# A change to a kernel

A Trainium2 kernel in Tile. Each change is traced through the code before it is run; then its result is given, and at the end why.

## The inputs

From the reference program:

~~~python
D_MODEL = 1024
BATCH = 1
SEQ = 512
DEPTH = 2
CTX_LEN = 256
GRID_W = 64
HEAD_DIM = 64
N_MOD = 9
D_FF = 2816
EPS = 1e-6
NEG_INF = -1e30
NA_HEADS = 4
NA_WIN_H_MAX = 8
NA_WIN_W = 16
NA_QCB = 16
NA_KCB = 32
NA_WIDTH = NA_HEADS * HEAD_DIM
POOL_WINDOWS = (2, 4, 8, 16)
POOL_GROUPS = 4
POOL_WIDTH = 256
POOL_GC = POOL_WIDTH // POOL_GROUPS
GQA_Q_HEADS = 8
GQA_KV_HEADS = 2
GQA_GROUP = GQA_Q_HEADS // GQA_KV_HEADS
GQA_QB = 128
GQA_Q_WIDTH = GQA_Q_HEADS * HEAD_DIM
GQA_KV_WIDTH = GQA_KV_HEADS * HEAD_DIM
ROPE_THETA = 10000.0
OFF_A_Q = 0
OFF_A_K = OFF_A_Q + NA_WIDTH
OFF_A_V = OFF_A_K + NA_WIDTH
OFF_B_U = OFF_A_V + NA_WIDTH
OFF_C_Q = OFF_B_U + POOL_WIDTH
OFF_C_K = OFF_C_Q + GQA_Q_WIDTH
OFF_C_V = OFF_C_K + GQA_KV_WIDTH
D_IN = OFF_C_V + GQA_KV_WIDTH
D_MIX = NA_WIDTH + POOL_WIDTH + GQA_Q_WIDTH
DEPTH_2 = 1
D_ATTN = D_MODEL // 2
N_HEADS = D_ATTN // HEAD_DIM
DILATED_GROUPS = ((128, 1), (512, 4), (2048, 16))
N_GROUPS = len(DILATED_GROUPS)
HYENA_ORDER = 2
def setup_inputs(seed=0):
    out = dict(first_inputs(seed))
    for name, value in second_inputs(seed + 1).items():
        if name != "x":
            out[name + "_2"] = value
    return out
def setup_inputs(seed=0):
    import zlib
    import numpy as np
    out = dict(_drawn_inputs(seed))
    spreads = {}
    factors = {'na_rpb': 8.0,
     'q_norm_g': 8.0,
     'k_norm_g': 8.0,
     'b_ada_2': 22.942,
     'b_in_2': 46.972,
     'conv_b_2': 54.204,
     'filt_freq_2': 5.054,
     'filt_bias_2': 5.985,
     'b_out_2': 8.0,
     'ln_b_2': 5.916}
    for name, (base, spread) in spreads.items():
        noise = np.random.default_rng([zlib.crc32(name.encode()), seed]).standard_normal(out[name].shape)
        drawn = base * np.exp(spread * noise) if base else spread * noise
        out[name] = __import__('jax').numpy.asarray(drawn.astype(out[name].dtype))
    for name, factor in factors.items():
        out[name] = (out[name] * factor).astype(out[name].dtype)
    return out
~~~

## The kernel

This version passes the check below. Parts that the changes do not touch are left out, as marked.

~~~python
import math
from contextlib import ExitStack, nullcontext
from itertools import chain
import numpy as np
import concourse.bass as bass
import concourse.tile as tile
from concourse import mybir
F32 = mybir.dt.float32
F32R = mybir.dt.float32r
I32 = mybir.dt.int32
AF = mybir.ActivationFunctionType
OP = mybir.AluOpType
AX = mybir.AxisListType
PSUM = bass.MemoryType.PSUM
DRAM = bass.MemoryType.DRAM
D = 1024
NX, NCTX = 512, 256
NT = NX + NCTX
KB = 8
# ... lines 20 to 22 left out
EPS = 1e-6
# ... lines 24 to 33 left out
class Net:
# ... lines 35 to 39 left out
        if self._dump is not None and name in self._dump:
            self.nc.sync.dma_start(self._dump[name], ap)
    def setup(self):
        tc, nc, a, es = self.tc, self.nc, self.a, self.es
        self.cp = es.enter_context(tc.tile_pool(name="cp", bufs=1))
# ... lines 45 to 61 left out
        nc.vector.memset(self.eps, EPS)
# ... lines 63 to 65 left out
        for i, n in enumerate(("c", "c_ctx")):
# ... lines 67 to 74 left out
        self.sqacc = cp.tile([128, NT], F32, name="sqacc")
# ... lines 76 to 91 left out
    def ada(self, n):
        nc, a = self.nc, self.a
        if n < 18:
            src, v = a["w_ada"][n // 9][:, (n % 9) * D:(n % 9 + 1) * D], slice(0, 2 if n < 14 else 1)
            boff = VEC["b_ada"] + 8 * n
        else:
            src, v = a["w_ada_2"][0][:, (n - 18) * D:(n - 17) * D], slice(2, 3)
            boff = VEC["b_ada_2"] + 8 * (n - 18)
        src = src.rearrange("(k p) c -> p k c", p=128)
        vs = range(3)[v]
        acc = self.dp and [self.dp.tile([128, 1024], F32, name=f"acc{i}", tag=f"acc{i}", bufs=1) for i in range(len(vs))]
        for k in range(KB):
            raw = self.fp.tile([128, 1024], F32, name="rawf", tag="rawf", bufs=self.nraw)
            nc.sync.dma_start(raw, src[:, k])
            if acc:
                for i, x in enumerate(vs):
                    if k:
                        nc.vector.scalar_tensor_tensor(acc[i], raw, self.cond[:, k, x:x + 1], acc[i], op0=OP.mult, op1=OP.add)
                    else:
                        nc.vector.tensor_scalar(acc[i], raw, self.cond[:, k, x:x + 1], None, op0=OP.mult)
            else:
                if k == 0:
                    ps = self.pd.tile([128, 512], F32, name="pad", tag="ada")
                for g in range(4):
                    nc.tensor.matmul(ps[32 * g:32 * g + 32, :256], self.cond[:, k], raw[:, 256 * g:256 * g + 256],
                                     start=k == 0, stop=k == 7, tile_position=(0, 32 * g))
            if k < 7:
                yield
        if acc:
            ps = self.pd.tile([128, 512], F32, name="pad", tag="ada")
            for i, x in enumerate(vs):
                for g in range(4):
                    nc.tensor.matmul(ps[32 * g:32 * g + 32, :256], self.pick[:, x], acc[i][:, 256 * g:256 * g + 256],
                                     start=i == 0, stop=i == len(vs) - 1, tile_position=(0, 32 * g))
        s = self.t512()[:, :256]
        nc.vector.tensor_copy(s, ps[:, :256])
        pt = self.pa.tile([128, 512], F32, name="padt", tag="aux")
        for b in range(2):
            nc.tensor.transpose(pt[:, 128 * b:128 * b + 128], s[:, 128 * b:128 * b + 128], self.ident)
        m = v.stop - v.start
        for b in range(2):
            nc.vector.tensor_tensor(
                self.mod[:, n, :, :m].rearrange("p (g b) v -> p g b v", b=2)[:, :, b],
                pt[:, 128 * b:128 * b + 128].rearrange("p (g w) -> p g w", g=4)[:, :, v],
                self.vec[:, boff:boff + 8].rearrange("p (g b) -> p g b", b=2)[:, :, b].unsqueeze(2).to_broadcast([128, 4, m]),
                OP.add)
    def ada_now(self, n):
        for _ in self.ada(n):
            pass
# ... lines 141 to 146 left out
    def product(self):
        return self.pm.tile([128, 512], F32, name="mm", tag="mm")
    def fill_chunk(self):
        while self.fillers and self.begun:
            self.fill()
    def fill(self, n=1):
        for _ in range(n):
            if self.fillers:
                self.begun = True
                if next(self.fillers[0], "end") == "end":
                    self.fillers.pop(0)
                    self.begun = False
    def streams(self, ctx=True):
        return (("x", 0, NX), ("c", NX, NCTX)) if ctx else (("x", 0, NX),)
    def t512(self):
        return self.tp.tile([128, 512], F32, name="t512", tag="t512", bufs=2)
    def parts(self, ctx):
        return ((0, 0, NX // 2), (0, NX // 2, NX // 2)) + (((1, NX, NCTX),) if ctx else ())
    def square(self, j, c0, n, eng=None):
        nc = self.nc
        if j == 0:
            nc.scalar.activation(self.sqacc[:, c0:c0 + n], self.h[:, j, c0:c0 + n], AF.Square)
            return
        for c in range(c0, c0 + n, 256):
            cs = slice(c, c + 256)
            sq = self.tp.tile([128, 256], F32, name="sq", tag="sq", bufs=2)
            nc.scalar.activation(sq, self.h[:, j, cs], AF.Square)
            (eng or nc.vector).tensor_tensor(self.sqacc[:, cs], self.sqacc[:, cs], sq, OP.add)
    def rstd_rows(self, src, c0, n, eps):
        nc = self.nc
        nt = n // 128
        ps = self.pa.tile([128, 512], F32, name="pms", tag="aux")
        for t in range(nt):
            nc.tensor.matmul(ps[:, t:t + 1], src[:, c0 + 128 * t:c0 + 128 * t + 128], self.ones[:, :1], start=True, stop=True)
        ms = self.tp.tile([128, 4], F32, name="ms", tag="ms", bufs=2)
        nc.vector.tensor_scalar(ms[:, :nt], ps[:, :nt], 1.0 / D, eps, op0=OP.mult, op1=OP.add)
        r = self.tp.tile([128, 4], F32, name="rs", tag="rs", bufs=2)
        nc.gpsimd.tensor_tensor(r[:, :nt], ms[:, :nt], self.mhalf[:, :nt], OP.pow)
        pb = self.pa.tile([128, 512], F32, name="prs", tag="aux")
        for t in range(nt):
            nc.tensor.transpose(pb[:, 128 * t:128 * t + 128], r[:, t:t + 1].to_broadcast([128, 128]), self.ident)
        return pb
    def open_aT(self, side, n=NT):
        self.aside = side
        self.aes = ExitStack()
        p = self.pool(self.aes, f"aT{self.nc.get_next_instruction_name()}", side=side)
        self.aT = tuple(p.tile([128, KB, n], F32R, name=f"aT{x}") for x in "hl")
        self.wes = ExitStack()
        self.W = self.pool(self.wes, f"W{self.nc.get_next_instruction_name()}", side=side)
# ... lines 196 to 208 stand in the diff
            t = t2[:, 256 * (j % 2):256 * (j % 2) + n]
            nc.vector.scalar_tensor_tensor(t, self.h[:, j, c0:c0 + n], gs[:, j:j + 1], pb[:, :n], op0=OP.mult, op1=OP.mult)
            sh = self.mod[:, ch, j, v:v + 1]
            hi, lo = (x[:, j, c0:c0 + n] for x in self.aT)
            nc.scalar.activation(hi, t, AF.Identity, bias=sh)
            nc.vector.scalar_tensor_tensor(lo, t, sh, hi.bitcast(F32), op0=OP.add, op1=OP.subtract)
    def early(self):
        return self.tc.high_priority(offset=AHEAD)
    def defer(self, fn, depth=2):
        self.late.append(fn)
        while len(self.late) > depth:
            self.late.pop(0)()
    def flush(self):
        while self.late:
            self.late.pop(0)()
    def split(self, hi, lo, src, eng=None):
        self.hi = self.nc.scalar.activation(hi, src, AF.Copy)
        return (eng or self.nc.vector).tensor_tensor(lo, src, hi.bitcast(F32), OP.subtract)
    def mm3(self, ps, w, a, first, last):
        mm = self.nc.tensor.matmul
        mm(ps, w[0], a[0], start=first, stop=False)
        mm(ps, w[0], a[1], start=False, stop=False)
        mm(ps, w[1], a[0], start=False, stop=last)
    def ffn(self, l, i, up, down, ctx, hand_over, beside=None):
        nc, aT = self.nc, self.aT
        ch = 9 * l + 3 * i
        parts = self.parts(ctx)
        whole = ((0, 0, NX), (1, NX, NCTX)) if ctx else ((0, 0, NX),)
        nt = NT if ctx else NX
        splits, nb = (SPLITS, 4) if ctx else (LAST_SPLITS, 5)
        self.nraw = 2
        hg = []
        with ExitStack() as es:
            self.fp = fp = self.pool(es, f"fp{l}{i}")
            down_pool = lambda: self.pool(es, f"dp{l}{i}", side="right" if beside else "left")
            dp = None if beside else down_pool()
            self.dp = dp if ctx else None
            def up_weights(f, pool=None):
                W = [[x.rearrange("p (k c) -> p k c", k=KB) for x in self.weights(up[f][:, 1024 * ab:1024 * ab + 1024], pool, eng=nc.gpsimd if f < 2 and ab else None)]
                     for ab in range(2)]
                return W, (fp.tile([128, nt], F32R, name="uh", tag="uh", bufs=nb), fp.tile([128, nt], F32R, name="ul", tag="ul", bufs=nb))
            def up_part(W, u, part):
                _, c0, n = part
                ps = []
                for ab in range(2):
                    p = self.product()
# ... lines 255 to 258 left out
                s = fp.tile([128, 512], F32, name="sil", tag="sil", bufs=1 if beside else 2)
# ... lines 260 to 262 left out
            def down_weights(f):
                raw = fp.tile([128, D], F32, name="rawf", tag="rawf", bufs=self.nraw)
# ... lines 265 to 268 left out
            def down_part(wd, us, part, fin):
                v, c0, n = part
# ... lines 271 to 274 left out
                for j in range(KB):
                    p = self.product()
# ... lines 277 to 281 left out
                    if fin:
                        self.square(j, c0, n)
            f0, pend = 0, None
            for n in splits[:-1]:
                us, wd = [], []
                for f in range(f0, f0 + n):
                    if f == 0 and not beside:
                        two = [up_weights(g) for g in range(2)]
                        for ps in (parts[:-1], parts[-1:]):
                            for W, u in two:
                                for part in ps:
                                    done, hi = up_part(W, u, part), self.hi
                        us += [u for W, u in two]
                    elif f > 1 or beside:
                        W, u = up_weights(f)
                        for part in (parts if f == 0 else whole):
                            done, hi = up_part(W, u, part), self.hi
# ... lines 299 to 307 left out
                    if f == f0 and pend is not None:
                        for part in whole:
                            down_part(*pend, part, False)
# ... lines 311 to 325 left out
            for part in parts:
                for W, u in Wu:
                    up_part(W, u, part)
                down_part(*pend, part, False)
                down_part(wd, [u for W, u in Wu], part, True)
                hand_over(part)
    def na_bias_scratch(self, l):
# ... lines 333 to 336 left out
        for ty, off in enumerate((0, -8, -16)):
# ... lines 338 to 356 left out
    def rope_tables(self, l):
# ... lines 358 to 361 left out
        for i, n in enumerate(("q_norm_g", "k_norm_g")):
# ... lines 363 to 368 left out
        for i in range(2):
            for s, gg in enumerate((g, gs)):
                nc.vector.tensor_tensor(tab[:, i, :, s], tab[:, i, :, s], gg[:, i].unsqueeze(1).to_broadcast([128, 4, 64]), OP.mult)
        return tab, g
    def head_norm(self, ps, nh, t, which, out):
# ... lines 374 to 380 left out
        nc.vector.tensor_scalar(ss[:, :nh], ss[:, :nh], 1.0 / 64, EPS, op0=OP.mult, op1=OP.add)
# ... lines 382 to 423 left out
    def pv_two(self, P, n, v, st, t, own=0):
# ... lines 425 to 427 left out
        if not odd:
            st["PT"] = [[self.ap.tile([128, 3, 2, 128], F32, name="PT", tag="PT", bufs=4) for _ in range(0, n, step)] for b in range(2)]
        st.setdefault("v", {})[odd] = v
        for b in range(2):
            for g, c0 in enumerate(range(0, n, step)):
# ... lines 433 to 452 left out
    def normalise(self, P, sm, act=False):
# ... lines 454 to 456 left out
        if act:
            nc.scalar.activation(P, P, AF.Copy, scale=r)
        else:
            nc.vector.tensor_scalar(P, P, r, None, op0=OP.mult)
    def soft(self, S, n, act=False):
# ... lines 462 to 464 left out
        nc.vector.tensor_reduce(nm, S, AX.X, OP.max, negate=True)
        P = self.ap.tile([128, 768], F32, name="P", tag="P", bufs=4)[:, :n]
        nc.scalar.activation(P, S, AF.Exp, bias=nm, accum_out=sm)
# ... lines 468 to 475 left out
    def pipeline(self, tasks, depth, beside=iter(()), steps=(), deep=None):
        n = len(tasks)
        ahead = depth
        def fill(m):
            for _ in range(steps[m] if m < len(steps) else 0):
                next(beside, None)
# ... lines 482 to 485 left out
        for m, t in enumerate(tasks):
# ... lines 487 to 495 left out
        for _ in beside:
            pass
    def stack_q(self, dst, a, b, src):
        nc = self.nc
        lo = self.wp.tile(list(src.shape), F32R, name="ql", tag="ql", bufs=2)
        for h, d in ((slice(0, 64), a), (slice(64, 128), b)):
            nc.scalar.activation(dst(d, h), src[h], AF.Copy)
            nc.vector.tensor_tensor(lo[h], src[h], dst(d, h).bitcast(F32), OP.subtract)
        nc.gpsimd.dma_start(dst(a, slice(64, 128)), lo[0:64])
        self.stacked = nc.gpsimd.dma_start(dst(b, slice(0, 64)), lo[64:128])
    def scores(self, S, q, ks, kl):
        for c, k in ks:
            n = k.stop - k.start
            for i, x in enumerate(kl):
                self.nc.tensor.matmul(S[:, c:c + n], q, x[:, k], start=i == 0, stop=i == 1)
    def mix(self, l, qctx, hand_over):
        nc, tc, a = self.nc, self.tc, self.a
        ch = 9 * l
        mm = nc.tensor.matmul
        aT, near = self.aT, self.aside
        far = "left" if near == "right" else "right"
        with ExitStack() as es, ExitStack() as fs, ExitStack() as rs:
# ... lines 518 to 528 left out
            with ExitStack() as ws:
                self.wp = self.pool(ws, f"wp{l}", side=near)
                unit = lambda i: self.unit(a["w_in"][l, i])
                def tok_major(W, tiles, ev):
                    for t in tiles:
                        p = self.product()
# ... lines 535 to 537 left out
                def feat_major(i, st, ev):
                    W = unit(i)
                    for b in range(2):
                        for nm, c0, n in st:
                            p = self.product()
# ... lines 543 to 546 left out
                def ev_kv(t, p):
# ... lines 548 to 550 left out
                    ts = slice(128 * t, 128 * t + 128)
                    def ev(pt):
                        for b in range(2):
                            h = slice(64 * b, 64 * b + 64)
# ... lines 555 to 568 left out
                def ev_qa(b, p, nm, c0, n):
                    if nm == "x":
                        nc.scalar.activation(qaT[:, b, :NX].rearrange("p (j r c) -> p r j c", j=4, c=16),
                                             p.rearrange("p (r j c) -> p r j c", j=4, c=16), AF.Copy, scale=0.125)
                    else:
                        nc.scalar.activation(qaT[:, b, NX:], p, AF.Copy, scale=0.125)
# ... lines 575 to 607 left out
            with ExitStack() as ats:
# ... lines 609 to 623 left out
                for j, c0 in enumerate((0, 8, 24, 32)):
# ... lines 625 to 645 left out
            parts = self.parts(qctx)
            def out_block(W, j, part, fin):
                v, c0, n = part
                p = self.product()
                for m, k in enumerate((4, 5, 6, 7, 2, 3, 0, 1)):
# ... lines 651 to 653 left out
                self.square(j, c0, n)
            late = []
            for j in range(KB):
                W = [x.rearrange("p (k c) -> p k c", k=KB) for x in self.weights(a["w_out"][l, j // 2][:, 1024 * (j % 2):1024 * (j % 2) + 1024])]
                if j < 5:
                    for part in (((0, 0, NX), (1, NX, NCTX)) if qctx else ((0, 0, NX),)):
                        out_block(W, j, part, False)
                else:
                    late.append(W)
            for part in parts:
                for j, W in enumerate(late):
                    out_block(W, 5 + j, part, True)
                hand_over(part)
# ... lines 667 to 672 left out
    def gqa_tasks(self, QS, KS, vc, oT, perm):
        tasks = []
        for i in range(4):
            st = {}
            for t in range(4):
                d = {}
                ts = slice(128 * t, 128 * t + 128)
                def scores(i=i, ts=ts, d=d):
                    d["S"] = []
                    for b in range(2):
                        S = self.ps.tile([128, 1024], F32, name="S", tag="s")
                        self.scores(S, QS[:, 2 * i + b, ts], [(0, slice(0, 512)), (512, slice(512, NT))], (KS[:, b], KS[:, 2 + b]))
# ... lines 685 to 695 left out
    def ctx_tasks(self, QS, KS, vc, qaT, kaT, va, oT):
        mm = self.nc.tensor.matmul
        tasks = []
        for i in range(6):
            st = {}
            for t in range(2):
                d = {}
                ts = slice(NX + 128 * t, NX + 128 * t + 128)
                def scores(i=i, ts=ts, d=d):
                    S = self.ps.tile([128, 1024], F32, name="S", tag="s")
                    for b in range(2):
                        r = slice(64 * b, 64 * b + 64)
                        if i < 4:
                            self.scores(S, QS[:, 2 * i + b, ts], [(512 * b, slice(NX, NT))], (KS[:, b], KS[:, 2 + b]))
                        else:
                            mm(S[:, 512 * b:512 * b + NCTX], qaT[r, i - 4, ts], kaT[r, i - 4, NX:], start=True, stop=True)
# ... lines 712 to 726 left out
    def na_tasks(self, qaT, kaT, va, vj, nab, oT, perm):
        nc = self.nc
        mm = nc.tensor.matmul
        tasks = []
        for p in range(2):
            st = {}
            for j in range(4):
# ... lines 734 to 736 left out
                def scores(j=j, p=p, c0=c0, d=d):
                    S = d["S"] = self.ps.tile([128, 1024], F32, name="S", tag="s")
                    rr = [slice(64 * b, 64 * b + 64) for b in range(2)]
                    for b, r in enumerate(rr):
                        k = kaT[r, p, :NX].rearrange("d (r c) -> d r c", c=64)[:, :, c0:c0 + 32]
                        mm(S[:, 512 * b:512 * b + 256].rearrange("q (y c) -> q y c", c=32), qaT[r, p, 128 * j:128 * j + 128], k,
                           start=True, stop=True)
                    for b, r in enumerate(rr):
                        mm(S[:, 512 * b + 256:512 * b + 512], qaT[r, p, 128 * j:128 * j + 128], kaT[r, p, NX:], start=True, stop=True)
                def soft(p=p, ty=ty, d=d):
                    S = d["S"]
                    d["P"] = []
                    for b in range(2):
# ... lines 750 to 756 left out
                        nc.scalar.activation(P, P, AF.Exp, bias=nm, scale=-1.0, accum_out=sm)
# ... lines 758 to 772 left out
    def pool_windows(self, U, qctx):
        nc, a = self.nc, self.a
        T = nc.gpsimd.tensor_tensor
        lo, hi = slice(0, 64), slice(64, 128)
        for _, c0, n in self.streams(qctx):
            o = c0 and 528
            e = n + 8
            for b in range(2):
                u = U[:, b, o:o + n + 16]
                w = self.ap.tile([128, NX + 16], F32, name="pw2", tag="pw2", bufs=1)
                s4 = self.sqacc[:, :NX + 16]
                T(w[:, 1:e + 8], u[:, 0:e + 7], u[:, 1:e + 8], OP.add)
                T(s4[:, 2:e + 7], w[:, 1:e + 6], w[:, 3:e + 8], OP.add)
                if b:
                    T(w[:, 4:e + 5], s4[:, 2:e + 3], s4[:, 6:e + 7], OP.add)
                    T(s4[hi, 8:e], w[hi, 4:e - 4], w[hi, 12:e + 4], OP.add)
                nc.gpsimd.tensor_copy(s4[lo, 8:e], w[lo, 8:e])
                rc = self.ap.tile([128, NX + 16], F32, name="rc", tag="pw2", bufs=1)
                nc.gpsimd.dma_start(rc[:, 8:e], a["pool_rc"][:, b, o + 8:o + e])
                T(s4[:, 8:e], s4[:, 8:e], rc[:, 8:e], OP.mult)
                T(u[:, 8:e], s4[:, 8:e], u[:, 8:e], OP.subtract)
    def pool_mix(self, l, U, oT, qctx, ap):
        nc, a = self.nc, self.a
        bd = ap.tile([128, 2, 128], F32, name="bd")
        nc.gpsimd.dma_start(bd, a["pool_bd"][l])
        for b in range(2):
            p = self.ps.tile([128, 1024], F32, name="pw", tag="s")
            o = VEC["pool_scale"] + 2 * l + b
            for s, (nm, c0, n) in enumerate(self.streams(qctx)):
                u0 = (8, 536)[s]
                nc.tensor.matmul(p[:, c0:c0 + n], bd[:, b], U[:, b, u0:u0 + n], start=True, stop=True)
                y = ap.tile([128, 512], F32, name="py", tag="py", bufs=2)
                nc.scalar.activation(y[:, :n], p[:, c0:c0 + n], AF.Identity, scale=self.vec[:, o:o + 1])
                d = [self.places(x[:, 2 + b, c0:c0 + n], not qctx) for x in oT]
                self.split(*d, y[:, :n] if qctx else y.rearrange("d (i r) -> d i r", r=4))
    def pool(self, es, name, bufs=1, **kw):
        return es.enter_context(self.tc.tile_pool(name=name, bufs=bufs, reuse_waits="tile", **kw))
    def split_tables(self):
        for n in range(4):
            raw = self.fp.tile([128, 1024], F32, name="rawf", tag="rawf", bufs=self.nraw)
            self.nc.sync.dma_start(raw, self.a["dft"][n // 2][:, 1024 * (n % 2):1024 * (n % 2) + 1024])
            tab = [self.dp.tile([128, 1024], F32R, name=f"tab{x}", tag=f"acc{x}", bufs=1) for x in range(2)]
            self.split(*tab, raw)
            for x in range(2):
                self.nc.gpsimd.dma_start(self.dft[n // 2, x, n % 2], tab[x])
            yield
    def dft_tables(self, pool, which):
        t = [pool.tile([128, 2, 1024], F32R, name=f"dt{x}", tag=f"dt{x}") for x in "hl"]
        for cs in range(2):
            for x in range(2):
                self.nc.gpsimd.dma_start(t[x][:, cs], self.dft[which, x, cs])
        return t
    def dft_forward(self, ps, tab, z, cs, par, kb):
        o = 128 * kb
        for n, r in enumerate((par, par + 2)):
# ... lines 828 to 836 stand in the diff
            nc.vector.scalar_tensor_tensor(x, k, -c, x, op0=OP.mult, op1=OP.add)
        nc.vector.tensor_scalar(x, x, PI_LO, -PI_LO, op0=OP.min, op1=OP.max)
        nc.scalar.activation(out, x, AF.Sin)
    def filters(self):
        nc, a = self.nc, self.a
        mm = nc.tensor.matmul
        self.dft = self.dr.tile([2, 2, 2, 128, 1024], F32R, name="dft")
        self.H = self.dr.tile([2, 2, 128, 4, 512], F32, name="Hs")
        self.H256 = self.dr.tile([2, 2, 512], F32, name="Hs256")
        with ExitStack() as es:
            fp = self.pool(es, "flt", side="right")
# ... lines 848 to 866 stand in the diff
            yield
            for cs in range(2):
                tab = [fp.tile([128, 4, 256], F32R, name=f"ft{x}", tag=f"ft{x}") for x in "hl"]
                raw = self.raw()
                load(raw, a["dft"][0][:, 1024 * cs:1024 * cs + 1024])
                with self.tc.issue_after(chain.ins):
                    self.split(*tab, raw.rearrange("p (r k) -> p r k", r=4), nc.gpsimd)
                for hf in range(2):
                    c = slice(256 * hf, 256 * hf + 256)
                    dec = fp.tile([128, 4, 256], F32, name="dec", tag="dec", bufs=2)
                    load(dec, a["decay"][:, :, c])
                    for o in range(2):
                        w4 = self.raw()[:, :256]
                        load(w4, a["filt_w4"][:, o, c])
                        if cs:
                            nc.vector.tensor_scalar(w4[64:128], w4[64:128], -1.0, None, op0=OP.mult)
                        w4s = [fp.tile([128, 256], F32R, name=f"w4{x}", tag=f"w4{x}") for x in "hl"]
                        self.split(*w4s, w4)
                        z = [fp.tile([128, 4, 256], F32R, name=f"z{x}", tag=f"z{x}") for x in "hl"]
                        for par in range(2):
                            p = self.product()
                            for i in range(2):
                                r = par + 2 * i
                                self.mm3(p[:, 256 * i:256 * i + 256], [x[:, 128 * r:128 * r + 128] for x in h4], w4s, True, True)
                            t = self.t512().rearrange("p (i c) -> p i c", i=2)
                            nc.vector.tensor_tensor(t, p.rearrange("p (i c) -> p i c", i=2), dec[:, par::2], OP.mult)
                            if par == 0 and cs == 0:
                                fbias = fp.tile([1, 256], F32, name="fbias", tag="fbias")
                                load(fbias, a["filt_bias"][:, o, c])
                                nc.vector.tensor_tensor(t[0:1, 0], t[0:1, 0], fbias, OP.add)
                                d = self.t512()
                                nc.vector.tensor_tensor(d[:, :256], t[:, 0], t[:, 1], OP.subtract)
                                pn = self.pa.tile([128, 512], F32, name="fn", tag="aux")
                                mm(pn[0:1, :256], self.ones[:, :1], d[:, :256], start=True, stop=True)
                                h256 = fp.tile([1, 256], F32, name="h256", tag="h256")
                                nc.scalar.activation(h256, pn[0:1, :256], AF.Copy, scale=1.0 / 512)
                                nc.gpsimd.dma_start(self.H256[o:o + 1, 0, c], h256)
                            self.split(z[0][:, par::2], z[1][:, par::2], t)
                        yield
                        for kb in range(2):
                            p = self.product()
                            for par in range(2):
                                for n, r in enumerate((par, par + 2)):
                                    self.mm3(p[:, 256 * par:256 * par + 256], [t[:, r, 128 * kb:128 * kb + 128] for t in tab],
                                             [x[:, r] for x in z], n == 0, n == 1)
                            H = fp.tile([128, 2, 256], F32, name="Hf", tag="Hf", bufs=2)
                            od = fp.tile([128, 256], F32, name="od", tag="od")
                            nc.scalar.activation(od, p[:, 256:], AF.Copy, scale=1.0 / 512)
# ... lines 915 to 926 left out
    def b2_block(self, W, evs, cols=slice(0, NX)):
        n = cols.stop - cols.start
        for b in range(2):
            p = self.product()
            for k in range(KB):
                self.mm3(p[:, :n], [w[:, 128 * b:128 * b + 128] for w in W[k]], [x[:, k, cols] for x in self.h2], k == 0, k == KB - 1)
# ... lines 933 to 938 left out
    def block2_norm(self, part):
        nc, h = self.nc, self.h
        _, c0, n = part
        cs, nt = slice(c0, c0 + n), n // 128
# ... lines 943 to 968 left out
        ps = self.pa.tile([128, 512], F32, name="pms", tag="aux")
        for t in range(nt):
            nc.tensor.matmul(ps[:, t:t + 1], self.sqacc[:, c0 + 128 * t:c0 + 128 * t + 128], self.ones[:, :1], start=True, stop=True)
# ... lines 972 to 974 left out
        nc.vector.tensor_scalar(ms[:, :nt], ps[:, :nt], 1.0 / D, EPS, op0=OP.mult, op1=OP.add)
# ... lines 976 to 978 left out
        ps = self.pa.tile([128, 512], F32, name="pms", tag="aux")
# ... lines 980 to 987 left out
        pb = self.pa.tile([128, 512], F32, name="prs", tag="aux")
        for t in range(nt):
            nc.tensor.transpose(pb[:, 128 * t:128 * t + 128], q[:, nt + t:nt + t + 1].to_broadcast([128, 128]), self.ident)
        gs = T("gs2", KB)
        nc.vector.tensor_scalar(gs, self.mod[:, 19, :, 0], 1.0, None, op0=OP.add)
        for j in range(KB):
# ... lines 994 to 998 left out
            nc.vector.scalar_tensor_tensor(t, h[:, j, cs], gs[:, j:j + 1], pb[:, :n], op0=OP.mult, op1=OP.mult)
            nc.scalar.activation(hi, t, AF.Identity, bias=sh)
            nc.vector.scalar_tensor_tensor(lo, t, sh, hi.bitcast(F32), op0=OP.add, op1=OP.subtract)
    def residual(self):
# ... lines 1003 to 1011 left out
        for t in range(4):
            for hf in range(2):
                xt = self.t512()
                self.transpose_to(lambda c: self.h[:, 4 * hf + c, 128 * t:128 * t + 128], 4,
                                  lambda pt: nc.scalar.activation(xt, pt, AF.Identity, bias=ra[:, 1, t:t + 1],
                                                                  scale=ra[:, 0, t:t + 1]))
                nc.vector.tensor_tensor(xt, xt, rows[:, 512 * hf:512 * hf + 512], OP.add)
                nc.gpsimd.dma_start(self.x2s[t, :, 512 * hf:512 * hf + 512], xt)
    def rows_of(self, rows, cols):
        for o in range(0, cols.shape[1], 4):
            self.transpose_to(lambda c: cols[:, o + c:o + c + 1].to_broadcast([128, 128]), 4,
# ... lines 1023 to 1046 left out
    def b2_attn(self):
        nc, tc, a = self.nc, self.tc, self.a
        mm = nc.tensor.matmul
        with ExitStack() as es, ExitStack() as rs:
# ... lines 1051 to 1058 left out
            def value(W, bv, t, s):
                p = self.product()
# ... lines 1061 to 1065 left out
            for x in range(2):
                cols = slice(NX // 2 * x, NX // 2 * x + NX // 2)
                for u in range(2):
                    self.b2_block(W[u], [lambda p, b=2 * u + bb: nc.scalar.activation(sg[:, b, cols], p, AF.Silu, bias=self.bias2(36 + b))
                                         for bb in range(2)], cols)
# ... lines 1071 to 1091 left out
            def queries(p_):
# ... lines 1093 to 1095 left out
                for g in range(3):
                    W = self.b2_units(5 + 9 * (p_ // 2) + 3 * (p_ % 2) + g)
                    for b in range(2):
                        p = self.product()
# ... lines 1100 to 1103 left out
                        else:
                            nc.scalar.activation(qT[:, g], p, AF.Identity, bias=bq[:, g, p_:p_ + 1], scale=scq[:, p_:p_ + 1])
                        yield
            def run(*work):
                for _ in chain(*work):
                    pass
            stage = self.stage_weights(bp)
            def staging(work):
                for k, x in enumerate(work):
                    if k % 2 == 0:
                        next(stage, None)
# ... lines 1115 to 1117 left out
            for s in range(2):
                for pp in range(2):
# ... lines 1120 to 1123 left out
                    if p_ == 0:
# ... lines 1125 to 1128 left out
                        self.product = lambda: self.pa.tile([128, 512], F32, name="pw", tag="aux")
                    st = {}
                    tasks = []
                    for r in range(4):
                        d = {}
                        ts = slice(128 * r, 128 * r + 128)
                        def scores(ts=ts, d=d, qT=qT, kT=kT):
                            S = d["S"] = sps.tile([128, 2, 1024], F32, name="S", tag="s")
                            for c, g, k in ((0, 0, slice(0, 512)), (512, 1, ts), (640, 2, ts)):
                                for b in range(2):
                                    rw = slice(64 * b, 64 * b + 64)
                                    mm(S[:, b, c:c + k.stop - k.start], qT[rw, g, ts], kT[rw, g, k], start=True, stop=True)
                        def soft(r=r, d=d, p_=p_):
                            d["P"] = []
                            for b in range(2):
# ... lines 1144 to 1146 left out
                                nc.vector.tensor_tensor_reduce(P, d["S"][:, b, :768], dist[:, r], -2.0 ** -(2 * p_ + b + 1), 3e38,
                                                               OP.add, OP.min, nm)
                                nc.scalar.activation(P, P, AF.Exp, bias=nm, scale=-1.0, accum_out=sm)
                                self.normalise(P, sm)
                                d["P"].append(P)
                        def prod(r=r, ts=ts, d=d, v=vals[s], pp=pp, st=st):
                            def val(b, c):
                                cs = slice(128 * pp + 64 * b, 128 * pp + 64 * b + 64)
# ... lines 1155 to 1170 left out
    def b2_rattn(self, sr):
        room = [self.ap.tile([128, 3, 512], F32, name="sr", tag=f"{x}T", bufs=2) for x in "qk"]
        room = [x[:, i] for x in room for i in range(2)]
        for u in range(4):
            W = self.b2_units(28 + u)
            for b in range(2):
                p = self.product()
# ... lines 1178 to 1183 left out
    def b2_merge_attn(self, sr):
        nc, a = self.nc, self.a
        self.m1 = self.dr.tile([KB, 128, 512], F32, name="m1")
        for q in range(2):
            P = self.proj(0, q)
            for b in range(4):
                j = 4 * q + b
                p = self.product()
# ... lines 1192 to 1265 left out
    def long_conv(self, es, z, x1, x2, hp):
        nc = self.nc
        yT = z
        if True:
# ... lines 1270 to 1272 left out
            for o in range(2):
# ... lines 1274 to 1277 left out
                for kb in range(2):
# ... lines 1279 to 1283 left out
                    for cs in range(2):
# ... lines 1285 to 1292 left out
                        if kb == 0 and cs == 1:
                            rows = self.sqacc[0:1, :512], T("e1")[0:1]
# ... lines 1295 to 1304 left out
                    for c0, c1 in (((0, 256), (256, 512)) if o and kb else ((0, 512),)):
                        cc = (slice(None), slice(None), slice(c0, c1))
# ... lines 1307 to 1313 left out
                        for n, (i, op) in enumerate(((0, OP.add), (0, OP.subtract), (1, OP.subtract), (1, OP.add))):
# ... lines 1315 to 1349 left out
    def b2_out(self):
        nc, tc, a = self.nc, self.tc, self.a
        with ExitStack() as es:
# ... lines 1353 to 1366 left out
            with ExitStack() as ws:
                self.wp = self.pool(ws, "b2ow", side="right")
                for q in range(2):
                    for b in range(4):
                        j = 4 * q + b
                        t = self.wp.tile([128, 2, 512], F32, name="mi", tag="mi", bufs=4)
                        for i, x in enumerate((self.sh, self.m1)):
                            last = nc.sync.dma_start(t[:, i], x[j])
                        p = self.product()
# ... lines 1376 to 1393 left out
            for r in range(4):
                for hf in range(2):
                    p = self.product()
# ... lines 1397 to 1399 left out
                    sl = slice(512 * hf, 512 * hf + 512)
                    with self.early() if r == 3 else nullcontext():
                        nc.vector.tensor_tensor(xs[:, r, sl], xs[:, r, sl], p, OP.add)
                        if hf == 0:
                            st = self.wp.tile([128, 2, 6], F32, name="st", tag="st", bufs=2)
                        nc.vector.bn_stats(st[:, hf], xs[:, r, sl])
                mv = self.wp.tile([128, 2], F32, name="mv", tag="mv", bufs=2)
                nc.vector.bn_aggr(mv, st)
                sc = self.wp.tile([128, 1], F32, name="sc", tag="sc", bufs=2)
                nc.vector.tensor_scalar(sc, mv[:, 1:2], 1e-5, None, op0=OP.add)
                nc.gpsimd.tensor_tensor(sc, sc, self.mhalf[:, 0:1], OP.pow)
                for hf in range(2):
                    sl = slice(512 * hf, 512 * hf + 512)
                    o = self.wp.tile([128, 512], F32, name="fo", tag="fo", bufs=4)
                    nc.vector.scalar_tensor_tensor(o, xs[:, r, sl], mv[:, 0:1], lg[:, sl], op0=OP.subtract, op1=OP.mult)
                    nc.vector.scalar_tensor_tensor(o, o, sc, lb[:, sl], op0=OP.mult, op1=OP.add)
                    nc.sync.dma_start(a["out"][0].rearrange("(i r) d -> r i d", r=4)[r][:, sl], o)
        self.aes.close()
    def block2(self):
        self.h2 = self.aT
        for n, o in zip("hl", self.h2):
            self.dump(f"h2{n}", o.bitcast(F32))
        with ExitStack() as self.hes:
            with ExitStack() as self.yes:
                self.b2_attn()
            hp = self.pool(self.hes, "b2z")
            self.yh = [hp.tile([128, 4, 512], F32R, name=f"yh{x}") for x in "hl"]
            self.b2_hyena()
            for n, o in zip("hl", self.yh):
                self.dump(f"yh{n}", o.bitcast(F32))
            self.b2_out()
    def run(self):
        tc, nc, a = self.tc, self.nc, self.a
        with self.es:
            self.setup()
            self.tp = self.es.enter_context(tc.tile_pool(name="tp", bufs=2))
            self.mhalf = self.cp.tile([128, 4], F32, name="mhalf")
            nc.vector.memset(self.mhalf, -0.5)
            self.na_mask = self.cp.tile([128, 3, 32], F32, name="na_mask")
            nc.gpsimd.dma_start(self.na_mask, a["na_mask"])
            self.na_t, self.flip = {}, 0
            self.open_psum()
            es = self.es
            es.callback(lambda: self.ges.close())
            self.open_aT("left")
            with ExitStack() as st:
                self.fp = self.pool(st, "fp0")
                spectra = self.filters()
                next(spectra)
# ... lines 1449 to 1464 stand in the diff
                for _ in range(99 if last else 8):
                    next(spectra, None)
                if last:
                    with tc.issue_after(self.spectra_out.ins):
                        self.na_bias_scratch(0)
                        self.na_bias_scratch(1)
            self.fillers = [self.ada(n) for n in range(2, 21)] + [self.split_tables()]
            self.dump("mod", self.mod[:, :2])
            nothing = lambda part: None
            for l in range(2):
                qctx = l == 0
                last = 3 * l
                self.ffn(l, 0, a["ffn1_up"][l], a["ffn1_down"][l], True,
                         nothing if self.upto <= last + 1 else lambda part: self.norm_mod(l, 1, part), None if l else beside)
                self.dump(f"h1{l}", self.h)
                if self.upto <= last + 1:
                    return self.stop()
                self.mix(l, qctx, nothing if self.upto <= last + 2 else lambda part: self.norm_mod(l, 2, part))
                self.dump(f"h2{l}", self.h)
                if self.upto <= last + 2:
                    return self.stop()
                if l == 1:
                    self.WX = self.pool(self.wxs, "wx", side="right")
                self.ffn(l, 2, a["ffn2_up"][l], a["ffn2_down"][l], qctx,
                         nothing if self.upto <= last + 3 else self.block2_norm if l else lambda part: self.norm_mod(1, 0, part))
                self.dump(f"h3{l}", self.h)
                if self.upto <= last + 3:
                    return self.stop()
            self.block2()
    def stop(self):
        self.fill_chunk()
        self.close_aT()
def arrays_of(i):
    c = np.ascontiguousarray
    A = {}
    def cols(v):
        return np.reshape(v, (-1, 128)).T
    A["hT"] = c(np.concatenate([i["x"][0], i["ctx"][0]], axis=0).T.reshape(KB, 128, NT).transpose(1, 0, 2))
    A["vecs"] = c(np.concatenate([cols(i[n]) for n in VEC], axis=1))
    for n in ("w_ada", "w_ada_2"):
        A[n] = c(i[n])
    for n in ("ffn1_up", "ffn2_up"):
        A[n] = c(i[n].reshape(2, KB, 128, 2, FB, 128).transpose(0, 4, 2, 3, 1, 5)).reshape(2, FB, 128, 2048)
    for n in ("ffn1_down", "ffn2_down"):
        A[n] = c(i[n])
    qh = np.concatenate([1024 + 64 * h + np.arange(64) for h in QORD])
    cols_in = np.concatenate([np.arange(0, 512), np.arange(768, 1024), np.arange(512, 768), qh, np.arange(1536, 1792)])
# ... lines 1512 to 1528 left out
    order += list(range(40, 52)) + list(range(52, 56))
    order += list(range(56, 72))
# ... lines 1531 to 1538 left out
    A["filt_w1"] = c(i["filt_w1_2"][0])
    A["filt_w2"] = c(i["filt_w2_2"][0])
    A["filt_w3"] = c(np.concatenate([i["filt_w3_2"][0]] * 2, axis=1))
    A["filt_b"] = c(np.concatenate([np.stack([i[n][0] for n in ("filt_b1_2", "filt_b2_2", "filt_b3_2", "filt_freq_2")], axis=1)] * 2))
# ... lines 1543 to 1547 left out
def constants():
# ... lines 1549 to 1554 left out
    S = np.concatenate([s * np.sin(x) for x, s in ((ang[0], -1), (ang[0], 1), (ang[1], -1), (ang[1], 1))], axis=1)
    K["rope"] = np.stack([C, S], axis=1).reshape(4, 128, 2, 64).transpose(1, 0, 2, 3).astype(f).copy()
    m = np.zeros((3, 16, 32), f)
    for ty, j in enumerate((0, 1, 3)):
        col = 16 * j + np.arange(16)[:, None]
        kc = (0, 8, 24, 32)[j] + np.arange(32)[None]
        c0 = np.clip(col - 8, 0, 48)
# ... lines 1562 to 1564 left out
    for g, w in enumerate((2, 4, 8, 16)):
# ... lines 1566 to 1584 left out
    C, S = np.cos(th), np.sin(th)
    S[:, 0] = np.where(tok % 2 == 0, np.cos(np.pi * tok / 2), np.sin(np.pi * tok / 2))
    C, S = C.astype(f), np.where(np.abs(S) < 1e-12, 0, S).astype(f)
# ... lines 1588 to 1595 left out
    K["posT"] = pos[tok].T.copy()
# ... lines 1597 to 1606 left out
def kernel(**inputs):
# ... lines 1608 to 1611 left out
    a = {n: nc.dram_tensor("in_" + n, v.shape, F32, kind="ExternalInput").ap() for n, v in arrays.items()}
# ... lines 1613 to 1617 left out
~~~

## The check

Each version is built for the chip and then run in the instruction-level simulator with its race detector on. The run must end, and the outputs must be finite and agree with the reference within bounds. A version can fail by a data race, a semaphore race, a deadlock, NaN or inf, wrong values, a read of memory that it has not written, or a refusal by the build. The simulator fills memory that was never written with NaN and refuses most reads of bytes that still belong to an earlier tile. Tile gives a tile its slot at its first write; tiles of one tag take their slots in the order in which the code first writes them, while other ready work may be reordered; a deadlock over slots is found when the kernel is built. The race detector takes semaphore waits and drains, with what follows from them, as order. Queue order serves between TensorE's matmuls and transposes, except in the row-tile case below; on another engine it does not order a compute instruction's write after an earlier compute instruction's read, whatever the distance. It also counts as data races, when nothing orders them, two engines on one PSUM bank and 32-partition quadrant, reads included; two matmuls from different row tiles of one tiling mode into one bank and quadrant; and two Pool instructions in which different Q7 cores both read or both write the same 16 partitions, the cores being counted from each operand's start partition. A wait on an engine's compute instruction covers its earlier compute instructions. Most reads of SBUF or PSUM bytes last written under another tensor's name are refused, padding included.

## Change 1, to the kernel above

~~~diff
--- before.py
+++ after.py
@@ -196,13 +196,13 @@
     def close_aT(self):
         self.wes.close()
         self.aes.close()
-    def norm_mod(self, l, i, part):
+    def norm_mod(self, l, i, part, pb=None):
         nc, ch = self.nc, 9 * l + 3 * i
         v, c0, n = part
         gs = self.tp.tile([128, KB], F32, name="gs", tag="gs", bufs=3)
         g = VEC["norm_g"] + (3 * l + i) * 8
         nc.vector.scalar_tensor_tensor(gs, self.mod[:, ch + 1, :, v], 1.0, self.vec[:, g:g + 8], op0=OP.add, op1=OP.mult)
-        pb = self.rstd_rows(self.sqacc, c0, n, EPS)
+        pb = pb or self.rstd_rows(self.sqacc, c0, n, EPS)
         for j in range(KB):
             if j % 2 == 0:
                 t2 = self.t512()
@@ -828,9 +828,10 @@
             self.mm3(ps, [t[:, cs, 256 * r + o:256 * r + o + 128] for t in tab], [x[:, r] for x in z], n == 0, n == 1)
     def sine(self, out, ps, b, f, pool):
         nc = self.nc
-        n = ps.shape[0]
-        x, k = (pool.tile([128, 512], F32, name="sx", tag="Hf", bufs=2)[:n] for _ in range(2))
-        nc.vector.tensor_scalar(x, ps, b, f, op0=OP.add, op1=OP.mult)
+        ps = ps if isinstance(ps, list) else [ps]
+        x, k = (pool.tile([128, 512], F32, name="sx", tag="Hf", bufs=2)[:, :256 * len(ps)] for _ in range(2))
+        for i, p in enumerate(ps):
+            nc.vector.tensor_scalar(x[:, 256 * i:256 * i + 256], p, b, f, op0=OP.add, op1=OP.mult)
         nc.vector.tensor_scalar(k, x, INV2PI, MAGIC, op0=OP.mult, op1=OP.add)
         nc.vector.tensor_scalar(k, k, MAGIC, None, op0=OP.subtract)
         for c in TWO_PI:
@@ -848,19 +849,25 @@
             load = nc.sync.dma_start
             posT = fp.tile([33, 512], F32, name="posT", tag="zh")
             w1 = fp.tile([33, 64], F32, name="w1")
-            w2 = fp.tile([64, 64], F32, name="w2")
-            w3 = fp.tile([64, 128], F32, name="w3")
+            w2 = fp.tile([128, 64], F32, name="w2")
+            w3 = fp.tile([128, 128], F32, name="w3")
             fb = fp.tile([128, 4], F32, name="fb")
-            for t, n in ((posT, "posT"), (w1, "filt_w1"), (fb, "filt_b"), (w2, "filt_w2"), (w3, "filt_w3")):
+            half = [slice(64 * i, 64 * i + 64) for i in range(2)]
+            cols = [slice(256 * i, 256 * i + 256) for i in range(2)]
+            for t, n in ((posT, "posT"), (w1, "filt_w1"), (fb, "filt_b"), (w2[half[0]], "filt_w2"), (w2[half[1]], "filt_w2"),
+                         (w3[half[0]], "filt_w3"), (w3[half[1]], "filt_w3")):
                 load(t, a[n])
-            hcur = posT
-            for n, w in enumerate((w1, w2, w3)):
-                p = self.product()[:64 if n < 2 else 128]
-                m = p.shape[0]
-                mm(p, w, hcur, start=True, stop=True)
-                hn = fp.tile([m, 512], F32, name="fh", tag=("zl", "zh", "zl")[n])
-                self.sine(hn, p, fb[:m, n:n + 1], fb[:m, 3:4], fp)
-                hcur = hn
+            p = self.product()[:, :256]
+            for i in range(2):
+                mm(p[half[i]], w1, posT[:, cols[i]], start=True, stop=True)
+            for n in range(2):
+                hcur = fp.tile([128, 256], F32, name="fh", tag=("zl", "zh")[n])
+                self.sine(hcur, p, fb[:, n:n + 1], fb[:, 3:4], fp)
+                p = [self.product()[:, :256] for _ in range(2)] if n else self.product()[:, :256]
+                for i in range(2):
+                    mm(p[i] if n else p[half[i]], (w3 if n else w2)[half[i]], hcur[half[i]], start=True, stop=True)
+            hcur = fp.tile([128, 512], F32, name="fh", tag="zl")
+            self.sine(hcur, p, fb[:, 2:3], fb[:, 3:4], fp)
             nc.vector.memset(hcur[64:128, 0:1], 0.0)
             h4 = [fp.tile([128, 512], F32R, name=f"h4{x}") for x in "hl"]
             chain = self.split(*h4, hcur)
@@ -1449,16 +1456,24 @@
                 self.ada_now(0)
                 for j in range(0, KB, 2):
                     nc.sync.dma_start(self.h[:, j:j + 2, :NX], a["hT"][:, j:j + 2, :NX])
-                for _ in range(1):
-                    next(spectra)
-                self.ada_now(1)
+                next(spectra)
+                scale = self.ada(1)
+                for _ in range(6):
+                    next(scale)
+                parts = self.parts(True)
+                def squares(part):
+                    for j in range(KB):
+                        self.square(j, *part[1:], nc.gpsimd if part[1] >= 256 else None)
+                squares(parts[0])
+                pb = self.rstd_rows(self.sqacc, *parts[0][1:], EPS)
+                for _ in scale:
+                    pass
                 for j in range(0, KB, 4):
                     nc.sync.dma_start(self.h[:, j:j + 4, NX:], a["hT"][:, j:j + 4, NX:])
-                for _, c0, n in self.parts(True):
-                    for j in range(KB):
-                        self.square(j, c0, n, nc.gpsimd if c0 >= 256 else None)
-                for part in self.parts(True):
-                    self.norm_mod(0, 0, part)
+                for part in parts[1:]:
+                    squares(part)
+                for part in parts:
+                    self.norm_mod(0, 0, part, None if part[1] else pb)
                 for _ in range(2):
                     next(spectra)
             def beside(last):
~~~

### Trace

1. The diff, hunk by hunk.
- Hunk 1: `norm_mod` takes an optional `pb`; when given, `rstd_rows` (two tiles of tag "aux" in pool `pa`) is skipped.
- Hunk 2: `sine` accepts a list of PSUM views; `x`, `k` (tag "Hf") become 128 partitions by 256·len(ps) columns.
- Hunk 3: `w2` [128,64] and `w3` [128,128] hold two copies; the filter network splits 512 positions into two 64-partition halves; product tiles (tag "mm"), tags "zl", "zh".
- Hunk 4: `ada(1)` is run for 6 steps; squares and `rstd_rows` of part 0 follow, giving `pb`; `ada(1)` then finishes; the remaining squares and `norm_mod` follow.

2. Hunk 3, the loads. `filt_w2` is [64,64] and goes into `w2[0:64]` and `w2[64:128]`. `filt_w3` is concatenated along axis 1 to [64,128] and goes into each half of `w3`. `filt_b` is `np.concatenate([...] * 2)` on axis 0, so [128,4] with rows 64..127 repeating rows 0..63. Do `fb[:, n:n + 1]` and `fb[:, 3:4]` suit both halves? Yes, through that repetition. Every byte of `w2`, `w3` is written before a matmul reads it.

3. Layer 1. `mm(p[half[i]], w1, posT[:, cols[i]], start=True, stop=True)`: i=0 writes partitions 0..63 from positions 0..255, i=1 writes partitions 64..127 from positions 256..511. Both operands start at SBUF partition 0 with K=33, so both matmuls use the same row tile; the outputs lie in quadrants 0-1 and 2-3 of one bank. The Trainium skill, "PSUM — Partial Sum Buffer", states that different column tiles may write one bank together on disjoint partitions, and that `first_mm` clears bits only in the quadrants written. All of `p[:, :256]` is written before `sine` reads it.

4. Layer 2, trip n=0. `hcur` [128,256] under "zl" is filled by `sine` with len(ps)=1. Then `p = self.product()[:, :256]` and `mm(p[half[i]], w2[half[i]], hcur[half[i]])`. i=0: row position 0, output partitions 0..63. i=1: row position 64, output partitions 64..127. These are different row tiles of one 64×64 mode into one bank. Is that the counted race? The check names "one bank and quadrant"; the first write covers quadrants 0-1, the second 2-3, so no quadrant is shared. The same skill page quotes a broader vendor sentence about row tiles and a bank, but its measured collision is for one bank × quadrant. Under the stated rule this closes, by `p[half[i]]`.

5. Layer 3, trip n=1. `hcur` under "zh" follows `posT`, whose last readers are the layer-1 matmuls, already traced. `p = [self.product()[:, :256] for _ in range(2)]`; `mm(p[i], w3[half[i]], hcur[half[i]])` with K=64, M=128. Row positions 0 and 64 both write all four quadrants, but into two live tiles, each [128,512] fp32, one 2 KiB bank apiece. No shared bank. The final `hcur` [128,512] under "zl" follows the n=0 tile, last read by the layer-2 matmuls. `sine` puts `p[0]` in columns 0..255 and `p[1]` in 256..511, which restores the position order. `memset(hcur[64:128, 0:1])` hits position 0 as before. Two "mm" tiles are live together; `up_part` also takes two in its `ab` loop, so the printed code needs nothing new, though the `bufs` of `pm` is left out.

6. Hunk 2. Input, scalars and output all start at partition 0. One PSUM input per `tensor_scalar`. With "Hf" at `bufs=2`, each call uses both slots and releases them at the `Sin` activation. SBUF growth per partition is nil, since `w2`, `w3` keep their row sizes. Other callers of `sine`, if any, are in lines left out.

7. Hunk 4, the generator. `ada` yields after k=0..6. Six `next(scale)` calls trace k=0..5; `for _ in scale` traces k=6, 7 and the tail. The accumulator `ps` (tag "ada", pool `pd`) stays open from k=0 to k=7. Does `rstd_rows` clear its written-bits? Its `start=True` matmuls go to "aux" tiles of `pa`, which are other live tiles and hence other banks. The accumulation is undisturbed.

8. Reads of `h` and `sqacc`. Part 0 is (0, 0, 256). `squares(parts[0])` reads `h[:, j, 0:256]`, loaded by the `:NX` DMAs above it. `rstd_rows` reads `sqacc[:, 0:256]`, written at j=0 and added for j=1..7. The context part (1, 512, 256) is squared after its load. The engine choice `part[1] >= 256` equals the old `c0 >= 256`. `norm_mod(0, 0, ·)` reads `mod[:, 1]`, written in the tail of `ada(1)`, which is traced earlier.

9. Lifetime of `pb` under tag "aux". Order of first writes: `pms` (A1), `prs` = `pb` (A2), `padt` of `ada(1)` (A3), then `pms`, `prs` for part 1 (A4, A5), and for part 2 (A6, A7). `pb` is released only after `norm_mod(0, 0, part 0)` reads `pb[:, :n]` for j=0..7, together with `gs`. `gs` reads `mod[:, 1]`, which comes from `pt` = A3. So A3 needs a slot while A2 is held. With one slot: A3 needs A2's release, which needs `gs`, which needs A3, a cycle. With two slots: A1 is released when `ms` is computed, A3 takes it; A4 takes it after the `mod` writes; A5 takes whichever frees first. No cycle there, even with strict rotation, since A4 after A2 depends only on part 0.

10. How many slots has "aux"? `open_psum` is left out. In the printed passing code, `rstd_rows` frees `pms` before `prs` is written, and `ada` uses one tile, so one slot would serve those lines. The printed lines show pools `pm`, `pa`, `pd` sharing 8 banks, without counts. The count cannot be formed; the cycle of step 9 exists only for a count of one, and no printed line sets it so.

11. `pb or self.rstd_rows(...)` takes the truth value of a tile handle. The passing `ada` tests `self.dp` and a list, not a tile. The Trainium skill does not say what a tile's truth value is. `None if part[1] else pb` hands `pb` to c0=0 only, which is the part it was computed for.

12. Other slots across the pause. "rawf" tiles of k≤5 are released by their own readers; k=6, 7 depend on nothing in the squares. "t512" (`bufs=2`): `s` of `ada(1)` is freed by its transposes before the `t2` tiles follow. "sq", "ms", "rs" keep their use pattern. No removed block takes a wait with it, since Tile derives the waits from the accesses.

13. Weighing. No fault follows from the printed lines. Two possible faults rest on unseen facts: a slot deadlock at build if "aux" has one slot (step 9), and a build error from step 11. The riskiest new access is the layer-2 pair from row tiles 0 and 64 into one bank, closed by `p[half[i]]`, which keeps the quadrants apart; the layer-3 pair is closed by its two product tiles. The forecast is a pass, with deadlock the likeliest alternative.

Verdict before the run: it passes the check (chance of passing: 66 in 100).

### Result

The version passed the check. It also gave the right result on a Trainium2 chip.

## Why change 1 passed

A near version failed with a data race:

~~~text
PsumBankConflict: PSUM bank conflict (core 0): PE WRITE(mm_166) and the earlier PE WRITE(mm_166) both use PSUM bank 4, partitions 0-31, and nothing orders them: the earlier instruction is PE instruction #21 and engine PE is only synchronized with PE instructions through #8. PSUM collision: two Tensor Engine matmuls from different row tiles (stationary operands at SBUF partitions 0 and 64, tiling mode 64x128) write the same PSUM bank quadrant (partitions 0-127 and 0-127) without ordering. The PE array runs different row tiles of one tiling mode concurrently; on trn2 this is NRT error 1004 (PSUM_COLLISION) at 4 or more fp32 columns per matmul and silently wrong sums at 1-2 columns.
[cut]
~~~

From that version to this one:

~~~diff
--- before.py
+++ after.py
@@ -829,6 +829,8 @@
     def sine(self, out, ps, b, f, pool):
         nc = self.nc
-        x, k = (pool.tile([128, 512], F32, name="sx", tag="Hf", bufs=2)[:, :ps.shape[1]] for _ in range(2))
-        nc.vector.tensor_scalar(x, ps, b, f, op0=OP.add, op1=OP.mult)
+        ps = ps if isinstance(ps, list) else [ps]
+        x, k = (pool.tile([128, 512], F32, name="sx", tag="Hf", bufs=2)[:, :256 * len(ps)] for _ in range(2))
+        for i, p in enumerate(ps):
+            nc.vector.tensor_scalar(x[:, 256 * i:256 * i + 256], p, b, f, op0=OP.add, op1=OP.mult)
         nc.vector.tensor_scalar(k, x, INV2PI, MAGIC, op0=OP.mult, op1=OP.add)
         nc.vector.tensor_scalar(k, k, MAGIC, None, op0=OP.subtract)
@@ -862,7 +864,7 @@
                 hcur = fp.tile([128, 256], F32, name="fh", tag=("zl", "zh")[n])
                 self.sine(hcur, p, fb[:, n:n + 1], fb[:, 3:4], fp)
-                p = self.product() if n else self.product()[:, :256]
+                p = [self.product()[:, :256] for _ in range(2)] if n else self.product()[:, :256]
                 for i in range(2):
-                    mm(p[:, cols[i]] if n else p[half[i]], (w3 if n else w2)[half[i]], hcur[half[i]], start=True, stop=True)
+                    mm(p[i] if n else p[half[i]], (w3 if n else w2)[half[i]], hcur[half[i]], start=True, stop=True)
             hcur = fp.tile([128, 512], F32, name="fh", tag="zl")
             self.sine(hcur, p, fb[:, 2:3], fb[:, 3:4], fp)
~~~

The weakest place was layer 3 of `filters`. There `w3[half[i]]` and `hcur[half[i]]` start at SBUF partitions 0 and 64, so the two matmuls are different row tiles, and with M=128 each writes all four quadrants.

The near version took one `self.product()` and wrote `p[:, cols[i]]`. Its message names that pair: both writes go to `mm_166` in bank 4, with stationary operands at partitions 0 and 64, mode 64x128, and partitions 0-127 each.

The rule comes from the message and from the Trainium skill, "PSUM — Partial Sum Buffer". Different row tiles of one tiling mode that write one bank and quadrant with nothing ordering them collide even on disjoint columns, and TensorE queue order does not separate them. At 256 columns the message gives error 1004.

The line `p = [self.product()[:, :256] for _ in range(2)]` gives each row tile its own live tile, and so its own 2 KiB bank. `sine` then reads the two tiles into columns 0..255 and 256..511.

Layer 2 still puts two row tiles in one bank, but `p[half[i]]` keeps them in quadrants 0-1 and 2-3. The vendor sentence on that skill page forbids the whole bank, which is wider than the message's rule. The chip run gave the right result with this form.

The trace in hindsight. Step 5 decided it: two product tiles give two banks, which removes the conflict the near version hit. Step 4 closed layer 2 by quadrant. Step 6 is inexact on one point: `Sin` reads only `x`, so `k` is released earlier, at its last read in the `TWO_PI` loop.

Several steps rested on left-out lines:
- Step 5 on the `bufs` of `pm`.
- Step 6 on other callers of `sine`.
- Steps 9 and 10 on the "aux" count in `open_psum`.

The build found no deadlock, so the one-slot cycle of step 9 does not arise. The build also accepted `pb or ...`, which rules out the build error of step 11. The pass does not show that the tile counts as true, since a false value would only compute the same rows again. The closing words of step 13 named layer 2 as riskiest, while the observed failure lay in layer 3.

To carry over. When a change splits a matmul into operand halves at SBUF partitions 0 and 64, check which PSUM bank and quadrants each half writes. Halves that cover the same quadrants need separate PSUM banks, as the two product tiles give here, or a wait or an explicit drain between them, because disjoint columns of one bank do not separate them.
